# A change to a kernel

A Trainium2 kernel in raw Bass. Each change is traced through the code before it is run; then its result is given, and at the end why.

## The inputs

From the reference program:

~~~python
D_MODEL = 1024
BATCH = 1
SEQ = 512
DEPTH = 2
N_A = DEPTH // 2
N_B = DEPTH - N_A
POOL_WINDOWS = (2, 4, 8, 16)
N_POOL_GROUPS = len(POOL_WINDOWS)
GROUP_CH = D_MODEL // N_POOL_GROUPS
HEAD_DIM = 64
N_Q_HEADS = D_MODEL // HEAD_DIM
N_KV_HEADS = 4
Q_PER_KV = N_Q_HEADS // N_KV_HEADS
WINDOW = 128
BLOCK = 128
ROPE_THETA = 10000.0
ATTN_SCALE = 1.0 / math.sqrt(HEAD_DIM)
NEG_INF = -1e30
D_FF = 2816
CONV_WIDTH = 3
RMS_EPS = 1e-6
N_MIXERS = 2
N_A_LAYERS = (DEPTH + 1) // 2
N_B_LAYERS = DEPTH // 2
NORM_EPS = 1e-5
D_FF_2 = 4 * D_MODEL
N_MOD = 6
S5_WIDTH = D_MODEL
S5_GROUP = 16
S5_GROUPS = S5_WIDTH // S5_GROUP
S5_STATE = 64
S5_CHUNK = 128
S5_DT_MIN = 0.001
S5_DT_MAX = 0.1
M2_D_INNER = 2 * D_MODEL
M2_HEADDIM = 64
M2_HEADS = M2_D_INNER // M2_HEADDIM
M2_GROUPS = 4
M2_HPG = M2_HEADS // M2_GROUPS
M2_STATE = 128
M2_CONV = 4
M2_CHUNK = 128
M2_CONV_DIM = M2_D_INNER + 2 * M2_GROUPS * M2_STATE
M2_IN_DIM = M2_D_INNER + M2_CONV_DIM + M2_HEADS
M2_DT_MIN = 0.001
def setup_inputs(seed=0):
    out = dict(first_inputs(seed))
    for name, value in second_inputs(seed + 1).items():
        if name != "x":
            out[name + "_2"] = value
    return out
def setup_inputs(seed=0):
    import zlib
    import numpy as np
    out = dict(_drawn_inputs(seed))
    spreads = {}
    factors = {'ffn_conv_b': 3.481,
     'norm_mix_g_2': 5.718,
     'norm_mlp_g_2': 3.869,
     's5_lambda_re_2': 64.0,
     's5_lambda_im_2': 64.0,
     's5_log_dt_2': 64.0,
     's5_b_re_2': 64.0,
     's5_b_im_2': 64.0,
     's5_c_re_2': 64.0,
     's5_c_im_2': 64.0,
     's5_b_glu_2': 8.0,
     'm2_conv_b_2': 43.194,
     'm2_d_2': 52.16,
     'm2_norm_g_2': 25.917}
    for name, (base, spread) in spreads.items():
        noise = np.random.default_rng([zlib.crc32(name.encode()), seed]).standard_normal(out[name].shape)
        drawn = base * np.exp(spread * noise) if base else spread * noise
        out[name] = jnp.asarray(drawn.astype(out[name].dtype))
    for name, factor in factors.items():
        out[name] = (out[name] * factor).astype(out[name].dtype)
    return out
~~~

## The kernel

This version passes the check below. Parts that the changes do not touch are left out, as marked.

~~~python
from contextlib import ExitStack, contextmanager
import numpy as np
import concourse.bass as bass
from concourse import mybir
P = 128
T = 512
D = 1024
DC = D // P
FF = 2816
FC = FF // P
FH = FC // 2
MC = 4 * D // P
MH = MC // 2
DI = 2 * D
# ... lines 15 to 17 left out
NB = T // P
TILE = 16 * P
HALF = FH * P
EPS_A, EPS_B = 1e-6, 1e-5
# ... lines 22 to 71 left out
           "coef_re": (15, 0, 2, 4, 6), "coef_im": (16, 1, 3, 5, 7)}
M2_STEP = {name: k + 1 for names in (
    ("dt_copied", "a_exp", "dt_exp", "dt_ln", "acs_hi_done", "rows_copied", "cdec_done"),
    ("dt_abs", "dt_onep", "acs_done", "acs_split", "decay_arg"), ("rows_t", "alast_done")) for k, name in enumerate(names)}
START = {"mod_kept": 1, "xbc_done": 3}
POOL_SET = {name: k + 1 for k, name in enumerate(("ones", "planes", "s5", "rows180", "rows181"))}
def eight(name, n=8):
# ... lines 79 to 87 stand in the diff
    table, n = [], 0
    for pieces in [(8, 2), (8, 8, 8), (8, 2)] + [(8, 2)] * 4:
        for p in pieces:
            n += p
            table.append(n)
    return table[:-1] + [n - 1]
ADDS = norm_adds_table()
# ... lines 95 to 98 left out
    def after(self, k=1):
# ... lines 100 to 116 left out
def build(nc, weights, ada, c_row, vecs, consts, x_in, x_rows, pos_in, s5_b, s5_c, out):
# ... lines 118 to 136 left out
    tg, tv, gl = place("tg", 2 * T), place("tv", 2 * T), place("gl", 2 * T)
    sq, sqsum, rstd = place("sq", 2 * T), place("sqsum", T), place("rstd", T)
    vec, mod = place("vec", NV), place("mod", 2 * ADA)
    gain, rcol = place("gain", DC), place("rcol", NB)
    mod_at = place("mod_at", 2)
    ident, perm, ones = place("ident", P), place("perm", P), place("ones", P)
# ... lines 143 to 145 left out
    ada_w, cond = place("ada_w", TILE, offset=A0 + 56 * KB), place("cond", D, offset=A0 + 24 * KB)
    x_tok = place("x_tok", NB * D, offset=A0)
# ... lines 148 to 166 left out
    b_c, c_c = place("s5_b", D, offset=A0 + 12 * KB), place("s5_c", D, offset=A0 + 16 * KB)
    plane5 = [[place(f"plane{u}{k}", D, offset=A0 + (32 + 8 * u + 4 * k) * KB) for k in range(2)] for u in range(2)]
    prod5 = [place("prod5", D, offset=A0), place("prod5_next", D, offset=A0 + 56 * KB)]
    cross5 = [place("cross5", D, offset=A0 + 8 * KB), place("cross5_next", D, offset=A0 + 60 * KB)]
# ... lines 171 to 173 left out
    b_again = place("b_again", D, offset=A0 + 28 * KB)
    bt_re = place("bt_re", D, offset=S0 + 16 * KB)
    bt_im = [place("bt_im0", T, offset=A0 + 22 * KB), place("bt_im1", T, offset=A0 + 54 * KB)]
    table5 = [place("table5", D, offset=A0 + 24 * KB), gl, tg, tv]
    par5 = [place(f"par5{k}", PAR5, offset=A0 + 9 * k * KB) for k in range(4)]
    tab5 = [place(f"tab5{k}", D, offset=A0 + (36 + 4 * k) * KB) for k in range(3)]
# ... lines 180 to 183 left out
    decay5 = [sqsum, rstd]
    PLANES5 = 10
    par_dram = nc.dram_tensor("par5_dram", (DC * P, PAR5), f32, kind="Internal").ap()
    tab_dram = nc.dram_tensor("tab5_dram", (DC * P, D), f32, kind="Internal").ap()
# ... lines 188 to 227 left out
    ps = nc.psum_tensor("ps", [P, 8 * T], f32).__enter__()
    def bank(b, cols=T, p0=0, p1=P, off=0):
        return ps[p0:p1, b * T + off:b * T + off + cols]
    NORM, SUMS = 4, 6
    TH = T // 2
    KV_SUMS = 7
# ... lines 234 to 236 left out
    def halved(t, c, h):
        return t[:, c * T + h * TH:c * T + (h + 1) * TH]
    def spread(h):
        return bank(NORM + h, TH, off=h * TH)
# ... lines 241 to 260 left out
    def keys(t, j, off=0):
# ... lines 262 to 279 left out
    def sem(name):
        if name not in sems:
            sems[name] = nc.semaphore(name).__enter__()
        return sems[name]
# ... lines 284 to 295 left out
    sq_ready, sq_added, norm_sum_done, std_done = sem("sq_ready"), sem("sq_added"), sem("norm_sum"), sem("std_done")
# ... lines 297 to 311 left out
    def _(sp):
        tokens = lambda b: sp.dma_start(x_tok[:, b * D:(b + 1) * D], x_rows[b * P:(b + 1) * P, :]).then_inc(sem(f"tok_landed{b}"), 16)
# ... lines 314 to 381 left out
        for h, c, n in stores:
            sp.wait_ge(sem("y_ready"), h * DC + c + n)
            sp.dma_start(as3(out[:, c * T:(c + n) * T], n)[:, :, h * TH:(h + 1) * TH],
                         as3(chunk(x, c, n), n)[:, :, h * TH:(h + 1) * TH]).then_inc(sem("y_stored"), 16)
        sp.wait_ge(sem("y_stored"), 16 * len(stores))
    @block.tensor
    def _(pe):
# ... lines 389 to 391 left out
        def kept_busy(n, b=7, off=T - P):
            for _ in range(n):
                nc.tensor.matmul(bank(b, P, off=off), ones[:, :], ones[:, :], start=True, stop=True)
# ... lines 395 to 518 left out
        def norm_sum(h=None):
            pe.wait_ge(sq_added, ADDS[C["sum"].n])
            for b in range(NB)[blocks(h)]:
                last = nc.tensor.matmul(bank(SUMS, 1, off=b), sqsum[:, b * P:(b + 1) * P], ones[:, 0:1], start=True, stop=True)
            last.then_inc(norm_sum_done, 1)
            C["sum"].after()
        def norm_spread(h=None):
            pe.wait_ge(rstd_ready, C["spread"].after())
            for b in range(NB)[blocks(h)]:
                last = nc.tensor.matmul(bank(NORM + (h or 0), P, off=b * P), rcol[:, b:b + 1].broadcast_to([P, P]), ident[:, :],
                                        start=True, stop=True)
            last.then_inc(rstd_spread, 1)
        def start_sum(name, c):
            b0, col = START_SUM[name]
            pe.wait_ge(sem("start_act"), START_STEP[f"{name}_sq{c}"])
            nc.tensor.matmul(bank(b0, TH, off=col), ones[:, :], sq[:, c % 4 * TH:(c % 4 + 1) * TH], start=(c == 0),
                             stop=(c == DC - 1)).then_inc(sem("start_pe") if c < DC - 1 else norm_sum_done, 1)
        def start_col(name, n):
            b0, col = START_COL[name]
            h = int(name[1])
            pe.wait_ge(std_done, n)
            for b in range(2):
                last = nc.tensor.matmul(bank(b0, 1, off=col + b), rstd[0:1, h * TH + b * P:h * TH + (b + 1) * P], ident[0:1, 0:1], start=True, stop=True)
            last.then_inc(sem("start_pe"), 1)
        sum_of, spread_of = [lambda: norm_sum(0), lambda: norm_sum(1)], [lambda: norm_spread(0), lambda: norm_spread(1)]
        def mixer_sums(h, *chunks):
            for c in chunks:
                pe.wait_ge(sem("start_act"), START_STEP[f"s{h}_sq{c}"])
                for b in range(2):
                    o = c % 4 * TH + b * P
                    last = nc.tensor.matmul(bank(SUMS, 1, off=2 * h + b), gl[:, o:o + P], ones[:, 0:1], start=(c == b == 0), stop=(c == DC - 1 and b == 1))
                last.then_inc(norm_sum_done if c == DC - 1 else sem("start_pe"), 1)
        def second_norm():
            mixer_sums(0, *range(DC))
            kept_busy(4)
            spread_of[0]()
            sum_of[1]()
            kept_busy(4)
        def mixer_root():
            mixer_sums(1, 5, 6, 7)
            kept_busy(1)
            spread_of[1]()
            kept_busy(6, 0, TH)
        m1_sum = lambda c: lambda: start_sum("m1", c)
        x1_sum = lambda c: lambda: start_sum("x1", c)
        def x1_last():
# ... lines 565 to 568 left out
            kept_busy(6, 2 * (g.n % 2), TH)
        def late_sums(*chunks):
            for c in chunks:
                pe.wait_ge(sem("start_act"), START_STEP[f"e1_sq{c}"])
                for b in range(2):
                    o = c % 4 * TH + b * P
                    last = nc.tensor.matmul(bank(SUMS, 1, off=2 + b), sq[:, o:o + P], ones[:, 0:1], start=(c == b == 0), stop=(c == DC - 1 and b == 1))
                last.then_inc(norm_sum_done if c == DC - 1 else sem("start_pe"), 1)
        def late_root():
            late_sums(5, 6, 7)
            spread_of[1]()
            kept_busy(6, 2 * (g.n % 2), TH)
        FIRST_HALF = {(0, 0, 0): lambda: kept_busy(6, 2 * (g.n % 2), 0), **{(0, 0, c + 1): m1_sum(c) for c in range(7)}, (1, 0, 0): m1_sum(7), (1, 0, 1): lambda: start_col("m1", 3), (1, 0, 2): spread_of[1],
                      **{(1, 0, c + 3): x1_sum(c) for c in range(5)}, (0, 1, 0): x1_last}
# ... lines 583 to 589 left out
        GLU_IN = {(0, 0, 3): lambda: (kept_busy(5), sum_of[1]()), (0, 0, 6): spread_of[1]}
        def transposed5(s):
# ... lines 592 to 594 left out
            if n == 0:
                kept_busy(8, 6)
# ... lines 597 to 604 left out
        def ffn(layer, hb):
            ab = 2 * FH * layer
            name = f"ffn{layer}_in_a"
            in_pair((name, name), (2, 2), h_hi, h_lo, hb, LATE_HALF if layer else FIRST_HALF, by_rows=bool(layer))
# ... lines 609 to 618 left out
        pe.wait_ge(sem("pool_set"), POOL_SET["ones"])
# ... lines 620 to 622 left out
        for b in range(NB):
            pe.wait_ge(sem("start_dve"), START_STEP[f"band{b}"])
            n = BW if b < NB - 1 else P
            for c in range(DC):
                o = c // 2 * BW
                last = nc.tensor.matmul(bank(c, n, off=b * P), x_tok[:, b * D + c * P:b * D + (c + 1) * P], band_tok[b][:, o:o + n],
# ... lines 629 to 631 left out
        def mixed(grp, h, parts=(0, 1)):
# ... lines 633 to 635 left out
            elif grp < 3:
                pe.wait_ge(sem("start_dve"), START_STEP[f"w_lo{grp}"])
# ... lines 638 to 640 left out
            for m in parts:
                for k in range(2):
                    c = 2 * grp + k
                    pe.wait_ge(pool_d, c + 1)
                    last = products(bank(MIX_BANK[h][grp], TH, off=m * TH), (c * 2 + m) * P, halved(dd_hi, c, h), halved(dd_lo, c, h), k == 0, k == 1)
# ... lines 646 to 668 left out
        kept_busy(6)
        pe.wait_ge(sem("tables_landed"), 48)
        starts("kproj")
        def key_block(h, k):
# ... lines 673 to 675 left out
            for m in range(2):
                last = products(bank(2 + m, TH, off=h * TH), o + (m * DC + k) * P, halved(hi, k, h), halved(lo, k, h), k == 0, k == DC - 1)
            return last
        def value_block(h, k):
            hi, lo = KV_IN[h]
            w0 = ((g.n + 1) % 2) * TILE + k * 256
            for n in (2 * h, 2 * h + 1):
                t0, dst = k * T + n * P, bank(n % 2, 256, off=256 * h)
                nc.tensor.matmul(dst, hi[:, t0:t0 + P], w_hi[:, w0:w0 + 256], start=(k == 0), stop=False)
# ... lines 685 to 725 stand in the diff
            b0, lo = score_bank(j), 0 if n else P
            if j == 0:
                pe.wait_ge(sem("band_set"), 1)
                pe.wait_ge(sem("v_copied"), 1)
                pe.wait_ge(sem("k_copied"), 2)
            elif HELD <= j <= EARLY:
                pe.wait_ge(sem("o_hi"), j - HELD + 1)
# ... lines 733 to 747 left out
        def query_part(t, m, at={}):
            u = (g.n + t) % 2
            pe.wait_ge(w_split, 2 * (g.n + t) + m + 1)
            if t:
                pe.wait_ge(sem("rope_parts"), 2 * t + m + 1)
            for k in range(DC):
                if k in at:
                    at[k]()
                if t == m == 0:
                    pe.wait_ge(h_ready, H_AT["q"] + k + 1)
                last = products(bank(6 + m), u * TILE + (m * DC + k) * P, chunk(h_hi, k), chunk(h_lo, k), k == 0, k == DC - 1)
            last.then_inc(tile_done if m else sem("even_done"), 1)
# ... lines 760 to 768 left out
        def weighed(j):
            n, gkv = UNIT[j]
            first = 0 if n else 1
            if j == EARLY:
                pe.wait_ge(sem("rope_parts"), 10)
                kept_busy(9, output_bank(j), 0)
# ... lines 775 to 783 left out
        def output_part(t, m, h, b, slot, split_at={}, ks=range(DC), first=True, final=True, root_at={}):
            o = slot * TILE
            for k in ks:
# ... lines 787 to 790 left out
                last = products(bank(b, TH, off=m * TH), o + (m * DC + k) * P, halved(h_hi, k, h), halved(h_lo, k, h), first and k == 0, final and k == DC - 1)
# ... lines 792 to 796 left out
                pe.wait_ge(sem("oproj_read"), t)
            if t == lo == 0:
                pe.wait_ge(sem("o_split"), 6 + m)
            last = output_part(t, m, 0, 6, (g.n + t) % 2, {}, range(lo, hi), p != 1, p != 0)
            if m and hi == DC:
                last.then_inc(tile_done if t < 2 else sem("oproj_half"), 1)
        def keys_turned():
# ... lines 804 to 810 stand in the diff
        for s in range(2, 8):
            query_part(s // 2, s % 2)
            scores(s - 2)
            if s > 2:
                turned(s - 3)
            rope_part(6 + s % 2, chunk(tg, s % 2))
            if s > 3:
# ... lines 818 to 825 left out
        for j in range(EARLY + 1, UNITS):
# ... lines 827 to 829 left out
            if j == UNITS - 1:
                pe.wait_ge(sem("oproj_read"), 4)
                kept_busy(4, 6)
# ... lines 833 to 893 left out
        def glu_high(*chunks):
            if 0 in chunks:
# ... lines 896 to 900 left out
            for k in chunks:
# ... lines 902 to 906 left out
        def glu_low(*chunks):
            for k in chunks:
# ... lines 909 to 971 left out
        def rows_turned(s):
# ... lines 973 to 979 left out
            nc.tensor.matmul(bank(7, P), ones[0:32, :], alast[0:32, :], start=True, stop=True).then_inc(sem("m2_pe"), 1)
# ... lines 981 to 1113 left out
        def last_sum():
            pe.wait_ge(sq_added, ADDS[C["sum"].n])
            for b in (2, 3):
                nc.tensor.matmul(bank(SUMS, 1, off=b), sqsum[:, b * P:(b + 1) * P], ones[:, 0:1], start=(b == 2), stop=False)
            kept_busy(2)
            pe.wait_ge(sq_ready, ADDS[C["sum"].n] + 1)
            for b in (2, 3):
                last = nc.tensor.matmul(bank(SUMS, 1, off=b), halved(sq, 1, 1)[:, (b - 2) * P:(b - 1) * P], ones[:, 0:1], start=False, stop=(b == 3))
            last.then_inc(norm_sum_done, 1)
            C["sum"].after()
        last_sum()
        kept_busy(1)
        spread_of[1]()
    @block.scalar
    def _(act):
# ... lines 1129 to 1131 left out
        def split_hi(parts=(0, 1)):
# ... lines 1133 to 1139 left out
            for part in parts:
                o = u * TILE + part * TILE // 2
                nc.scalar.activation(w_hi[:, o:o + TILE // 2], raw[:, o:o + TILE // 2], ACT.Copy).then_inc(w_hi_done, 1)
# ... lines 1143 to 1163 left out
                step()
            for _ in range(left - 2 * n):
                step()
        def square(src, dst, **scaled):
            if C["sq"].n > 1:
                act.wait_ge(sq_added, C["sq"].now(1))
            nc.scalar.activation(dst, src, ACT.Square, **scaled).then_inc(sq_ready, 1)
# ... lines 1171 to 1180 stand in the diff
                square(chunk(x, c), chunk(sq, c % 2))
        def x_halves(h, *chunks):
            for c in chunks:
                act.wait_ge(x_ready, C["x"].after())
                square_half(x, c, h)
        def split_halves(h, chunks, dst, shift=None):
            for c in chunks:
# ... lines 1188 to 1190 left out
                nc.scalar.activation(halved(dst, c, h), tg[:, s * TH:(s + 1) * TH], ACT.Identity, bias=0.0 if shift is None else shift(c)).then_inc(h_hi_done, 1)
        def mixer_squares(h, *chunks):
            for c in chunks:
                act.wait_ge(x_ready, C["x"].after())
                if c >= 4:
                    act.wait_ge(sem("start_pe"), START_STEP[f"s{h}_sum{c - 4}"])
                nc.scalar.activation(gl[:, c % 4 * TH:(c % 4 + 1) * TH], halved(x, c, h), ACT.Square).then_inc(sem("start_act"), 1)
        def second_norm(f_half, eps, dst, shift=None):
            f_half(0, 0)
            f_half(1, 0)
            norm_std(EPS_A, 0)
# ... lines 1202 to 1210 left out
            norm_std(eps, 0)
            split_hi((0,))
            split_halves(0, range(4), dst, shift)
            norm_std(EPS_A, 1)
            split_halves(0, range(4, DC), dst, shift)
            split_hi((1,))
            mixer_squares(1, *range(DC))
            norm_std(eps, 1)
            split_halves(1, range(DC), dst, shift)
            g.after(2)
        def stream_hi(c, h):
            act.wait_ge(x_ready, C["x"].after())
            nc.scalar.activation(halved(KV_IN[h][0], c, h), halved(x, c, h), ACT.Identity, scale=v("kv_norm", c)).then_inc(h_hi_done, 1)
# ... lines 1224 to 1231 stand in the diff
            norm_std(EPS_A, 0)
            split_hi()
            stream_hi(0, 0)
            stream_squares(0, 0)
            f_half(0, 1)
            for c in (1, 2):
                stream_hi(c, 0)
# ... lines 1239 to 1242 left out
            f_half(1, 1)
            stream_hi(4, 0)
            stream_hi(5, 0)
            norm_std(EPS_A, 1)
            stream_hi(6, 0)
            stream_squares(0, 4)
            stream_hi(7, 0)
# ... lines 1250 to 1255 stand in the diff
            stream_hi(6, 1)
            stream_hi(7, 1)
            g.after(2)
        def single_norm(f_half, dst, shift, gate=None, second_first=False):
            f_half(0, 0)
            f_half(1, 0)
            norm_std(EPS_B, 0)
# ... lines 1263 to 1276 left out
            norm_std(EPS_B, 1)
# ... lines 1278 to 1288 left out
        def split_norm(dst, shift=None, at=None):
            for c in range(DC):
# ... lines 1291 to 1294 left out
                nc.scalar.activation(chunk(dst, c), chunk(tg, c % 2), ACT.Identity, bias=b).then_inc(h_hi_done, 1)
        def sv(k):
            return small[:, k * 32:(k + 1) * 32]
        def start_step(name, ins):
            ins.then_inc(sem("start_act"), 1)
            return START_STEP[name]
        act.wait_ge(sem("pool_set"), POOL_SET["ones"])
        nc.scalar.activation(tok_ss[:, NB:], ones[:, 0:1], ACT.Sqrt)
        for b in range(NB):
            act.wait_ge(sem(f"tok_landed{b}"), 16)
            at = start_step(f"sq{b}", nc.scalar.activation(sq[:, :], x_tok[:, b * D:(b + 1) * D], ACT.Square, accum_out=tok_ss[:, b:b + 1]))
            act.wait_ge(sem("start_act"), at)
            start_step(f"std{b}", nc.scalar.activation(rcol[:, b:b + 1], tok_ss[:, b:b + 1], ACT.Sqrt, bias=EPS_A, scale=1.0 / D))
        act.wait_ge(raw_landed[0], C["land0"].after(16))
        for grp in range(4):
            ins = nc.scalar.activation(w_hi[:, grp * T:(grp + 1) * T], raw[:, grp * T:(grp + 1) * T], ACT.Copy)
# ... lines 1311 to 1315 left out
        for c in range(DC):
            act.wait_ge(sem("start_pe"), START_STEP[f"d{c}"])
            nc.scalar.activation(chunk(dd_hi, c), bank(c), ACT.Identity, scale=v("mix_pre", c)).then_inc(sem("pool_dhi"), 1)
        def start_square(name, c, src, **scaled):
            if c >= 4:
                act.wait_ge(sem("start_pe"), START_STEP[f"{name}_sum{c - 4}"])
            start_step(f"{name}_sq{c}", nc.scalar.activation(sq[:, c % 4 * TH:(c % 4 + 1) * TH], src, ACT.Square, **scaled))
        def mixed_copy(grp):
            act.wait_ge(tile_done, grp + 1)
            for m in range(2):
                ins = nc.scalar.activation(halved(f, 2 * grp + m, 1), bank(MIX_BANK[1][grp], TH, off=m * TH), ACT.Identity,
                                           scale=v("pool_scale", 2 * grp + m))
            ins.then_inc(pool_out, 1)
        def start_std(name):
            b0, col = START_SUM[name]
            h = int(name[1])
            act.wait_ge(norm_sum_done, C["norm"].after())
            nc.scalar.activation(rstd[0:1, h * TH:(h + 1) * TH], bank(b0, TH, 0, 1, off=col), ACT.Sqrt, bias=EPS_A).then_inc(std_done, 1)
# ... lines 1334 to 1336 left out
        for grp in range(4):
            act.wait_ge(sem("start_pe"), START_STEP[f"mixed{grp}"])
            for m in range(2):
                start_square("m0", 2 * grp + m, bank(grp, TH, off=m * TH), scale=v("pool_scale", 2 * grp + m))
        start_std("m0")
        act.wait_ge(rstd_spread, 1)
        start_step("rstd_copied", nc.scalar.activation(halved(sqsum, 0, 0), spread(0), ACT.Copy))
# ... lines 1344 to 1371 left out
        def decay_functions():
            act.wait_ge(sem("s5_angles"), 1)
            nc.scalar.activation(sv(6), sv(1), ACT.Exp)
            nc.scalar.activation(sv(7), sv(4), ACT.Tanh, scale=0.5)
            nc.scalar.activation(sv(8), sv(3), ACT.Sin)
            nc.scalar.activation(sv(9), sv(3), ACT.Sin, scale=0.5).then_inc(sem("s5_funcs"), 1)
        def rope_sines(s):
            if s == 5:
                act.wait_ge(sem("angles"), 1)
                nc.scalar.activation(cosT[:, :], sinT[:, :], ACT.Sin, scale=0.5).then_inc(sem("half_sin"), 1)
                nc.scalar.activation(chunk(tv, 1), sinT[:, :], ACT.Sin).then_inc(sem("full_sin"), 1)
        def ffn(layer):
            wcol, bcol = 3 * 2 * FC * layer, 2 * FC * layer
            hidden = Count()
            def conv_glu(u):
                j = hidden.now()
                for m, t in ((0, tg), (1, tv)):
                    nc.scalar.activation(chunk(t, u), bank(2 * u + m), ACT.Identity,
                                         scale=v("conv_w", j + (wcol + 2 * 2 * FC + m * FC)),
                                         bias=v("conv_b", j + (bcol + m * FC))).then_inc(conv_pre, 1)
                split_hi()
                act.wait_ge(gate_conv, C["conv"].after())
                nc.scalar.activation(chunk(gl, u), chunk(tg, u), ACT.Gelu_apprx_tanh).then_inc(gelu_done, 1)
                act.wait_ge(prod_done, C["prod"].after())
                nc.scalar.activation(chunk(a_hi, slot.now()), chunk(gl, u), ACT.Copy).then_inc(a_hi_done, 1)
# ... lines 1397 to 1399 left out
            def copy_out(u):
                nc.scalar.activation(chunk(f, out_chunk.now()), bank(2 * u), ACT.Copy).then_inc(acc_free["act"], 1)
# ... lines 1402 to 1412 left out
            def transposed5(s):
# ... lines 1414 to 1420 left out
                nc.scalar.activation(bt_re[:, :], ps[:, 6 * T:8 * T], ACT.Copy).then_inc(sem("b5_copied"), 1)
                act.wait_ge(sem("bt_psum"), 2 * n + 2)
                for k in range(2):
                    ins = nc.scalar.activation(bt_im[k][:, :], bank(4 + k), ACT.Copy)
# ... lines 1425 to 1431 left out
            def tables5(s):
                for j in ((0, 1), (2, 3), (4,), (5,), (6,), (7,))[s]:
# ... lines 1434 to 1436 left out
                    nc.scalar.activation(cos, sin, ACT.Sin, scale=3.1415925).then_inc(sem("half5"), 1)
                    nc.scalar.activation(sin, sin, ACT.Sin, scale=6.283185)
# ... lines 1439 to 1441 left out
                    nc.scalar.activation(cos, cos, ACT.Identity, scale=-2.0, bias=1.0).then_inc(sem("table5"), 1)
# ... lines 1443 to 1459 left out
                stream_norm(f_half)
        ffn(0)
        rope_done, qraw = sem("rope_done"), sem("qraw")
        def query_hi(*chunks):
            for c in chunks:
                nc.scalar.activation(chunk(h_hi, c), chunk(x, c), ACT.Identity, scale=v("mix_pre", 8 + c)).then_inc(h_hi_done, 1)
        act.wait_ge(sem("kv_half"), 1)
# ... lines 1467 to 1474 stand in the diff
            nc.scalar.activation(key_raw(m), bank(2 + m), ACT.Copy).then_inc(qraw, 1)
        g.after()
        act.wait_ge(tile_done, tile_at(g.n))
        act.wait_ge(rstd_ready, C["norm"].n)
        for n in range(NB):
            ins = nc.scalar.activation(v_tok[:, (n + 1) * 256:(n + 2) * 256], bank(n % 2, 256, off=256 * (n // 2)), ACT.Identity, scale=rcol[:, n:n + 1])
        ins.then_inc(sem("v_copied"), 1)
# ... lines 1482 to 1485 left out
        nc.scalar.activation(unit_r[:, :], ident[:, :], ACT.Copy)
        nc.scalar.activation(band_r[:, :], masks[:, 256:512], ACT.Copy).then_inc(sem("band_set"), 1)
        def exps(j):
# ... lines 1489 to 1494 left out
            for hh in range(4):
                o = (j % 2) * 1024 + hh * 256 + lo
                nc.scalar.activation(s_sb[:, o:o + 256 - lo], bank(b0 + hh // 2, 256 - lo, off=256 * (hh % 2) + lo), ACT.Exp, scale=0.125,
                                     bias=mx[:, b + 4 + hh:b + 5 + hh], accum_out=mx[:, b + 12 + hh:b + 13 + hh])
            nc.scalar.activation(mx[:, b + 16:b + 20], mx[:, b + 8:b + 12], ACT.Exp).then_inc(sem("exp_done"), 1)
        def query_raw(t, m):
# ... lines 1501 to 1506 left out
            nc.scalar.activation(chunk(tg, m), bank(6 + m), ACT.Copy).then_inc(qraw, 1)
        def copy_weights(j):
# ... lines 1509 to 1515 left out
            nc.scalar.activation(p_t[:, (j % 2) * 1024 + lo:(j % 2) * 1024 + 1024], ps[:, b0 * T + lo:(b0 + 2) * T], ACT.Copy).then_inc(sem("pt_copied"), 1)
        def output_hi(j):
            act.wait_ge(sem("o_done"), j + 1)
            nc.scalar.activation(head_block(h_hi, j), as3(bank(output_bank(j), 256), 2), ACT.Copy).then_inc(sem("o_hi"), 1)
        def output_held(j):
            act.wait_ge(sem("o_done"), j + 1)
            nc.scalar.activation(held(j), as3(bank(output_bank(j), 256), 2), ACT.Copy).then_inc(sem("o_hi"), 1)
        def held_hi(j):
            act.wait_ge(sem("o_hi"), j + 1)
            nc.scalar.activation(head_block(h_hi, j), held(j), ACT.Copy).then_inc(sem("o_hi"), 1)
        def take(t, h, b):
            for m in range(2):
                square(bank(b, TH, off=m * TH), halved(sq, m, h))
            for m in range(2):
                ins = nc.scalar.activation(halved(f, 2 * t + m, h), bank(b, TH, off=m * TH), ACT.Copy)
# ... lines 1531 to 1536 left out
        for m in range(2):
            act.wait_ge(rope_done, m + 1)
            for half in range(2):
                dst0 = (2 * m + half) * (P + T) + P
                for to in range(2):
                    ins = nc.scalar.activation(kdup[64 * to:64 * to + 64, dst0:dst0 + T],
                                               sq[64 * half:64 * half + 64, m * T:(m + 1) * T], ACT.Copy)
# ... lines 1544 to 1576 left out
        norm_std(EPS_A, 0)
# ... lines 1578 to 1582 left out
        norm_std(EPS_A, 0)
# ... lines 1584 to 1592 left out
        norm_std(EPS_A, 1)
        for c in range(DC):
            act.wait_ge(x_ready, C["x"].after())
            if c < 4:
                act.wait_ge(norm_sum_done, C["norm"].n)
            else:
                act.wait_ge(sem("start_pe"), START_STEP[f"e1_sum{c - 4}"])
            nc.scalar.activation(sq[:, c % 4 * TH:(c % 4 + 1) * TH], halved(x, c, 1), ACT.Square).then_inc(sem("start_act"), 1)
        norm_std(EPS_A, 1)
# ... lines 1602 to 1610 left out
        def decays5(j):
# ... lines 1612 to 1614 left out
            nc.scalar.activation(as3(decay5[j % 2][:, :], 4)[:, :, 1:], row, ACT.Copy).then_inc(sem("decay_set"), 1)
        def feature5(m):
# ... lines 1617 to 1622 left out
            nc.scalar.activation(by_token(chunk(f, m)), in_order(bank(m if m < 4 else m % 2)), ACT.Copy).then_inc(sem("u_ready"), 1)
        def kernels5(j):
# ... lines 1625 to 1627 left out
            for i in range(4):
                rows = slice(32 * i, 32 * i + 32)
                nc.scalar.activation(as3(k5[j % 2], Q5)[rows, :, rows], as3(bank(2 + (j + 1) % 2, P, 32 * i, 32 * i + 32), Q5),
                                     ACT.Copy).then_inc(sem("k5_copied"), 1)
# ... lines 1632 to 1634 left out
        def hi5(j):
            act.wait_ge(sem("y5_read"), j + 1)
            nc.scalar.activation(chunk(h_hi, j), chunk(f, j), ACT.Copy).then_inc(h_hi_done, 1)
# ... lines 1638 to 1661 left out
        def glu(u, first=None):
            j, b = oc.now(), 2 * u if first is None else first
            nc.scalar.activation(chunk(tg, u), bank(b), ACT.Identity, bias=v("b_glu", j)).then_inc(sem("glu_pre"), 1)
            nc.scalar.activation(chunk(tv, u), bank(b + 1), ACT.Sigmoid, bias=v("b_glu", j + DC)).then_inc(sem("glu_pre"), 1)
# ... lines 1666 to 1674 left out
        def gate_half(t, h):
# ... lines 1676 to 1680 left out
            nc.scalar.activation(halved(gl, u, h), bank(2 * u, TH, off=h * TH), ACT.Identity, bias=v("b_glu", j)).then_inc(sem("glu_pre"), 1)
            nc.scalar.activation(halved(tv, u, h), bank(2 * u + 1, TH, off=h * TH), ACT.Sigmoid, bias=v("b_glu", j + DC)).then_inc(sem("glu_pre"), 1)
# ... lines 1683 to 1687 left out
        def mlp(layer):
            ar = Count(4 * FH + 2 * MH * layer)
            rsq = Count(2 * MH * layer)
            def relu(u):
# ... lines 1692 to 1694 left out
                for t in (tg, tv):
                    act.wait_ge(sem("relu_sq"), rsq.after())
                    nc.scalar.activation(chunk(a_hi, hc.now()), chunk(t, u), ACT.Copy).then_inc(a_hi_done, 1)
# ... lines 1698 to 1728 left out
        nc.scalar.activation(dt_v, bank(2 * (g.n % 2), T, 0, 32), ACT.Identity, bias=v("dt_bias", 0, 32)).then_inc(sem("m2_act"), 1)
# ... lines 1730 to 1732 left out
        def conv_silu(u):
            act.wait_ge(sem("xbc_done"), xd.now(2))
            for m, t in ((0, tg), (1, tv)):
                nc.scalar.activation(chunk(t, u), bank(2 * u + m), ACT.Identity, scale=v("m2_conv_w", xc.now() + (3 * XC + m)),
                                     bias=v("m2_conv_b", xc.now() + m)).then_inc(conv_pre, 1)
            split_hi()
            act.wait_ge(gate_conv, gc.after())
            nc.scalar.activation(chunk(xbc, xc.now()), chunk(tg, u), ACT.Silu).then_inc(sem("xbc_done"), 1)
# ... lines 1741 to 1744 left out
        def softplus_parts(s):
            if s == 0:
                act.wait_ge(sem("m2_dve"), M2_STEP["dt_abs"])
                nc.scalar.activation(dt_e, dt_z, ACT.Exp, scale=-1.0).then_inc(sem("m2_act"), 1)
# ... lines 1749 to 1751 left out
        def decay_parts(s):
            if s == 0:
                act.wait_ge(sem("m2_dve"), M2_STEP["acs_done"])
                nc.scalar.activation(acs_part[0], acs_row, ACT.Copy).then_inc(sem("m2_act"), 1)
            elif s == 2:
# ... lines 1757 to 1759 left out
                nc.scalar.activation(dt_t[:, :], bank(6, P, off=P), ACT.Copy).then_inc(sem("m2_act"), 1)
            elif s == 3:
# ... lines 1762 to 1764 left out
                nc.scalar.activation(cdec[:, :], bank(7, P), ACT.Exp, scale=float(D)).then_inc(sem("m2_act"), 1)
# ... lines 1766 to 1768 left out
        def last_taps():
            act.wait_ge(tile_done, tile_at(g.now()))
            for m, b in enumerate(LAST_X_BANKS):
                nc.scalar.activation(chunk(x_taps, m), bank(b), ACT.Identity, scale=v("m2_conv_w", xc.n + (3 * XC + m)),
                                     bias=v("m2_conv_b", xc.n + m)).then_inc(conv_pre, 1)
# ... lines 1774 to 1779 left out
        def bc_copy(i):
# ... lines 1781 to 1784 left out
            nc.scalar.activation(bc_tok[:, :], bank(7, 2 * P), ACT.Copy).then_inc(sem("bc_copied"), 1)
        def below(i, a):
# ... lines 1787 to 1790 left out
            nc.scalar.activation(lm, bank(6), ACT.Relu, scale=-1.0).then_inc(sem("below"), 1)
        def decays(i, a, made=False):
# ... lines 1793 to 1796 left out
            nc.scalar.activation(lm, lm, ACT.Exp, scale=-1.0).then_inc(sem("exps"), 1)
        def gate_tanh(i):
# ... lines 1799 to 1805 left out
            nc.scalar.activation(z_gate[:, :], bank(4), ACT.Tanh, scale=0.5).then_inc(sem("tanh_done"), 1)
# ... lines 1807 to 1809 left out
        def y_features(i):
# ... lines 1811 to 1814 left out
            for q_ in range(4):
                ins = nc.scalar.activation(y_scaled[:, q_ * P:(q_ + 1) * P], bank(3, P, off=q_ * P), ACT.Identity,
                                           scale=v("m2_norm", 4 * grp + q_))
            ins.then_inc(sem("yn_done"), 1)
            act.wait_ge(sem("yn_done"), i + 1)
            nc.scalar.activation(y_block(a_hi, i), as3(y_scaled[:, :], 4), ACT.Copy).then_inc(sem("y_hi"), 1)
# ... lines 1821 to 1858 left out
    def _(dve):
# ... lines 1860 to 1910 left out
        def rstd_of(h=None):
            dve.wait_ge(std_done, C["norm"].after())
            nc.vector.reciprocal(rcol[:, blocks(h)], rcol[:, blocks(h)]).then_inc(rstd_ready, 1)
# ... lines 1914 to 1939 left out
        def post_halves(h, chunks, gains, src=None, ready=None, rstd_all=None):
            steps = []
            for i in range(len(chunks) + 1):
# ... lines 1943 to 1947 left out
                if i:
                    xc = halved(x, chunks[i - 1], h)
                    dve.wait_ge(dve_step, steps[i - 1])
                    nc.vector.tensor_tensor(xc, xc, halved(f, chunks[i - 1], h), ADD).then_inc(x_ready, 1)
# ... lines 1952 to 2056 left out
        for b in range(NB):
            dve.wait_ge(sem("start_act"), START_STEP[f"std{b}"])
            dve.wait_ge(dve_step, mark(nc.vector.reciprocal(rcol[:, b:b + 1], rcol[:, b:b + 1])))
# ... lines 2060 to 2064 left out
        def pool_w_lo(grp):
            if grp < 3:
                dve.wait_ge(sem("start_act"), START_STEP[f"w_hi{grp}"])
# ... lines 2068 to 2084 left out
        def start_rstd(name):
# ... lines 2086 to 2088 left out
            dve.wait_ge(sem("start_pe"), START_STEP[f"{name}_col"])
            nc.vector.reciprocal(rcol[:, 2 * h:2 * h + 2], bank(b0, 2, off=col)).then_inc(rstd_ready, 1)
        start_rstd("m0")
        rstd_on_all()
        dve.wait_ge(sem("start_act"), START_STEP["rstd_copied"])
# ... lines 2094 to 2282 left out
        def ffn(layer):
# ... lines 2284 to 2347 left out
                    tiles(f"ffn{layer}_out_b", add_out, (out_chunk, 1), splits="last", then=more_turns5 if layer else constants5, last=2)
            def add_half(t, h):
                free, u = evacuated(t, h)
                d = halved(f, 6 + t, h)
                nc.vector.tensor_tensor(d, d, bank(2 * u, TH, off=h * TH), ADD).then_inc(free, 1)
# ... lines 2353 to 2503 left out
        def turn_out(j):
# ... lines 2505 to 2512 left out
            nc.vector.tensor_tensor(blocks4(tg), on_both(sin), blocks4(v), MUL).then_inc(sem("turned_out"), 1)
        def join_out(j):
            t = t5[j % 2]
            dve.wait_ge(sem("turned_out"), j + 1)
            nc.vector.tensor_tensor(t[:, 0:T], t[:, 0:T], tg[:, T:2 * T], SUB).then_inc(sem("t_re"), 1)
            nc.vector.tensor_tensor(t[:, T:2 * T], t[:, T:2 * T], tg[:, 0:T], ADD).then_inc(sem("t_im"), 1)
# ... lines 2519 to 2549 left out
        def glu(u):
# ... lines 2551 to 2553 left out
            nc.vector.scalar_tensor_tensor(xx, chunk(tg, u), mod[:, bass.ds(oc.now() + 16, 1)], xx, MUL, ADD).then_inc(acc_free["dve"], 1)
# ... lines 2555 to 2564 left out
        def mlp(layer):
# ... lines 2566 to 2588 left out
            def residual_half(t, h):
                free, u = evacuated(t, h)
                xx, at = halved(x, 6 + t, h), ADA * layer + 46 + t
                nc.vector.scalar_tensor_tensor(xx, bank(2 * u, TH, off=h * TH), mod[:, at:at + 1], xx, MUL, ADD).then_inc(free, 1)
            if layer == 0:
                single_norm(residual_half, lambda c: gain[:, c:c + 1], lambda c: mod[:, ADA + c:ADA + c + 1])
            else:
# ... lines 2596 to 2608 left out
                for c, n in ((0, 4), (4, 2), (6, 2)):
                    on_all = spread(1).rearrange("p (o t) -> p o t", o=1).broadcast_to([P, n, TH])
                    second = lambda t: as3(chunk(t, c, n), n)[:, :, TH:T]
                    nc.vector.tensor_tensor(second(x), second(f), on_all, MUL).then_inc(sem("y_ready"), n)
# ... lines 2613 to 2669 left out
        def decay_parts(s):
# ... lines 2671 to 2673 left out
            elif s == 2:
                dve.wait_ge(sem("m2_act"), M2_STEP["rows_copied"])
                dve.wait_ge(sem("m2_pe"), M2_STEP["alast_done"])
                nc.vector.scalar_tensor_tensor(decay[:, :], bank(7, P), float(D), acs_t[:, :], MUL, SUB).then_inc(sem("m2_dve"), 1)
# ... lines 2678 to 2780 left out
        def residual_half(t, h):
            free, u = evacuated(t, h)
            xx = halved(x, 6 + t, h)
            nc.vector.scalar_tensor_tensor(xx, bank(2 * u, TH, off=h * TH), mod[:, ADA + 22 + t:ADA + 23 + t], xx, MUL, ADD).then_inc(free, 1)
# ... lines 2785 to 2787 left out
    def _(gp):
# ... lines 2789 to 2791 left out
        def zero(done, cols=slice(0, T)):
            if done:
                gp.wait_ge(norm_sum_done, done)
            gp.memset(sqsum[:, cols], 0.0).then_inc(sq_zero, 1)
# ... lines 2796 to 2817 left out
        def single_adds(second=(6, 7)):
# ... lines 2819 to 2910 left out
        gp.wait_ge(norm_sum_done, C["norm"].n)
# ... lines 2912 to 3124 left out
~~~

## The check

Each version is built for the chip and then run in the instruction-level simulator with its race detector on. The run must end, and the outputs must be finite and agree with the reference within bounds. A version can fail by a data race, a semaphore race, a deadlock, NaN or inf, wrong values, a read of memory that it has not written, or a refusal by the build. The simulator fills memory that was never written with NaN and refuses most reads of bytes that still belong to an earlier tile.

## Change 1, to the kernel above

~~~diff
--- before.py
+++ after.py
@@ -79,9 +79,9 @@
     return tuple(f"{name}{c}" for c in range(n))
 START_STEP = {name: k + 1 for names in (
     ("sq0", "std0", "sq1", "std1", "sq2", "std2", "sq3", "std3", "w_hi0", "w_hi1", "w_hi2")
-    + eight("m0_sq") + ("rstd_copied",) + eight("x0_sq") + eight("m1_sq") + eight("x1_sq") + eight("k0_sq") + eight("k1_sq") + eight("e1_sq") + eight("s0_sq") + eight("s1_sq"),
+    + eight("m0_sq") + ("rstd_copied",) + eight("x0_sq") + eight("m1_sq") + eight("x1_sq") + eight("k0_sq") + ("k0_part",) + eight("k1_sq") + ("k1_part",) + eight("e1_sq") + eight("s0_sq") + eight("s1_sq"),
     eight("d") + eight("mixed", 3) + eight("m0_sum", 4) + ("mixed3", "m0_sum4", "m0_sum5", "m0_sum6", "m0_col")
-    + eight("x0_sum", 7) + ("x0_col",) + eight("m1_sum", 7) + ("m1_col",) + eight("x1_sum", 7) + ("x1_col",) + eight("k0_sum") + eight("k1_sum", 7) + eight("e1_sum", 7) + eight("s0_sum", 7) + eight("s1_sum", 7),
+    + eight("x0_sum", 7) + ("x0_col",) + eight("m1_sum", 7) + ("m1_col",) + eight("x1_sum", 7) + ("x1_col",) + ("k0_batch0", "k0_batch1", "k1_batch0", "k1_batch1") + eight("e1_sum", 7) + eight("s0_sum", 7) + eight("s1_sum", 7),
     eight("band", 4) + eight("w_lo", 3)) for k, name in enumerate(names)}
 FULL, FA, FB, XA, XB = "full", "fa", "fb", "xa", "xb"
 def norm_adds_table():
@@ -685,41 +685,50 @@
                 nc.tensor.matmul(dst, hi[:, t0:t0 + P], w_lo[:, w0:w0 + 256], start=False, stop=False)
                 last = nc.tensor.matmul(dst, lo[:, t0:t0 + P], w_hi[:, w0:w0 + 256], start=False, stop=(k == DC - 1))
             return last
-        def stream_sums(h, *chunks):
-            for c in chunks:
-                pe.wait_ge(sem("start_act"), START_STEP[f"k{h}_sq{c}"])
-                for b in range(2):
-                    o = c % 4 * TH + b * P
-                    last = nc.tensor.matmul(bank(KV_SUMS, 1, off=2 * h + b), tg[:, o:o + P], ones[:, 0:1],
-                                            start=(h == c == b == 0), stop=(h == b == 1 and c == DC - 1))
-                last.then_inc(norm_sum_done if h and c == DC - 1 else sem("start_pe"), 1)
+        def stream_batch(h, second):
+            pe.wait_ge(sem("start_act"), START_STEP[f"k{h}_sq{4 * second + 3}"])
+            if h and not second:
+                pe.wait_ge(sem("start_act"), START_STEP["k0_part"])
+            for i in range(4):
+                last = nc.tensor.matmul(bank(KV_SUMS, TH, 32 * i, 32 * i + 32), ones[:, 0:32], tg[:, i * TH:(i + 1) * TH], start=not second, stop=bool(second))
+            last.then_inc(sem("start_pe"), 1)
+        def stream_col(h):
+            pe.wait_ge(sem("start_act"), START_STEP[f"k{h}_part"])
+            for b in range(2):
+                o = h * TH + b * P
+                last = nc.tensor.matmul(bank(KV_SUMS, 1, off=TH + 2 * h + b), sqsum[:, o:o + P], ones[:, 0:1], start=True, stop=True)
+            if h:
+                last.then_inc(norm_sum_done, 1)
         pe.wait_ge(w_split, 2 * (g.n + 1))
         for k in range(4):
             if k == 3:
                 kept_busy(3)
             key_block(0, k)
-        stream_sums(0, 0, 1, 2, 3)
+        stream_batch(0, 0)
+        kept_busy(2, SUMS, TH)
         sum_of[1]()
         pe.wait_ge(w_split, 2 * (g.n + 2))
         pe.wait_ge(acc_free["dve"], freed["dve"]["kproj"])
         for k in range(4):
             value_block(0, k)
         for k in range(4, DC):
-            if k == 7:
+            if k == 6:
                 spread_of[1]()
             key_block(0, k)
             last = value_block(0, k)
         last.then_inc(sem("kv_half"), 1)
-        stream_sums(0, 4, 5, 6, 7)
+        stream_batch(0, 1)
         for k in range(6):
+            if k == 2:
+                stream_col(0)
             key_block(1, k)
             value_block(1, k)
-        stream_sums(1, 0, 1, 2, 3)
+        stream_batch(1, 0)
         key_block(1, 6)
         key_block(1, 7).then_inc(tile_done, 1)
         value_block(1, 6)
         value_block(1, 7).then_inc(tile_done, 1)
-        stream_sums(1, 4, 5, 6, 7)
+        stream_batch(1, 1)
         g.after(2)
         def scores(j):
             n, gkv = UNIT[j]
@@ -804,7 +813,7 @@
             pe.wait_ge(sem("angles"), 2)
             rope_part(4, key_raw(0))
             rope_part(5, key_raw(1))
-        query_part(0, 0, {7: norm_spread})
+        query_part(0, 0, {2: lambda: stream_col(1), 7: norm_spread})
         query_part(0, 1, {2: keys_turned})
         rope_part(6, chunk(tg, 0))
         rope_part(7, chunk(tg, 1))
@@ -1171,10 +1180,10 @@
             C["sq"].after()
         def square_half(src, c, h):
             square(halved(src, c, h), halved(sq, c % 2, h))
-        def norm_std(eps, h=None, scale=1.0, sums=SUMS):
+        def norm_std(eps, h=None, scale=1.0, sums=SUMS, off=0):
             act.wait_ge(norm_sum_done, C["norm"].after())
             b = blocks(h)
-            nc.scalar.activation(rcol[:, b], bank(sums, b.stop - b.start, off=b.start), ACT.Sqrt, bias=eps, scale=scale).then_inc(std_done, 1)
+            nc.scalar.activation(rcol[:, b], bank(sums, b.stop - b.start, off=off + b.start), ACT.Sqrt, bias=eps, scale=scale).then_inc(std_done, 1)
         def x_squares():
             for c in range(DC):
                 act.wait_ge(x_ready, C["x"].after())
@@ -1224,8 +1233,11 @@
         def stream_squares(h, *chunks):
             for c in chunks:
                 if h or c >= 4:
-                    act.wait_ge(sem("start_pe"), START_STEP[f"k{h}_sum{c - 4}" if c >= 4 else f"k0_sum{c + 4}"])
+                    act.wait_ge(sem("start_pe"), START_STEP[f"k{h}_batch0" if c >= 4 else "k0_batch1"])
                 nc.scalar.activation(tg[:, c % 4 * TH:(c % 4 + 1) * TH], halved(x, c, h), ACT.Square).then_inc(sem("start_act"), 1)
+        def stream_part(h):
+            act.wait_ge(sem("start_pe"), START_STEP[f"k{h}_batch1"])
+            nc.scalar.activation(halved(sqsum, 0, h), bank(KV_SUMS, TH), ACT.Copy).then_inc(sem("start_act"), 1)
         def stream_norm(f_half):
             f_half(0, 0)
             f_half(1, 0)
@@ -1250,6 +1262,7 @@
             stream_squares(0, 5, 6, 7)
             stream_hi(0, 1)
             stream_hi(1, 1)
+            stream_part(0)
             for c in range(2, 6):
                 stream_hi(c, 1)
                 stream_squares(1, c - 2)
@@ -1467,8 +1480,9 @@
         query_hi(0, 1, 2, 3, 4)
         stream_squares(1, 4, 5, 6, 7)
         split_hi()
+        stream_part(1)
         query_hi(5)
-        norm_std(EPS_A, sums=KV_SUMS)
+        norm_std(EPS_A, scale=D / 32.0, sums=KV_SUMS, off=TH)
         query_hi(6, 7)
         act.wait_ge(tile_done, tile_at(g.n))
         for m in range(2):
~~~

### Trace

1. The diff, hunk by hunk.
- `START_STEP`: `start_act` gains `k0_part` and `k1_part`. On `start_pe`, 15 `k*_sum` names give way to four `k*_batch*` names.
- PE: `stream_sums` is replaced by `stream_batch` (bank 7, columns 0:256, four quadrants, `ones[:, 0:32]` against `tg`) and `stream_col` (bank 7, columns 256 to 259, from `sqsum`). `kept_busy(2, SUMS, TH)` is added on bank 6, and `spread_of[1]` moves from k=7 to k=6.
- PE: `stream_col(1)` is placed at k=2 of `query_part(0, 0)`.
- ACT: `norm_std` gains `off`.
- ACT: the waits of `stream_squares` are renamed, and the new `stream_part` copies bank 7 into `sqsum`.
- ACT: `stream_part(0)` follows `stream_hi(1, 1)`.
- ACT: `stream_part(1)` follows `split_hi()`, and `norm_std` takes `scale=D / 32.0, off=TH`.

2. Counts. ACT now increments `start_act` in the order k0_sq0..7, k0_part, k1_sq0..3, k1_sq4..7, k1_part, then the `e1` squares. `stream_part(0)` stands after `stream_squares(0, 5, 6, 7)` and before `stream_squares(1, 0)`, which matches the table. PE increments `start_pe` four times: batch (0,0), (0,1), (1,0), (1,1). `norm_sum_done` still rises once, now in `stream_col(1)`. The tables agree.

3. Shapes and operands. Each batch matmul has a stationary [128, 32], a moving [128, 256] and an output of 32 partitions by 256 fp32, starting at partition 0, 32, 64 or 96. The Trainium skill, "TensorE: Matmul & The Clock Gate", allows column tiles at those four starts. Columns 0:256 and 256:260 lie inside one 512-column bank. Whether the builder has a further check here, the Trainium skill does not say.

4. Accumulation bits. The Trainium skill, "PSUM — Partial Sum Buffer", states that a start matmul clears the bits, not the data, of the whole bank on the quadrants it writes. Does any start fall between the two batches of a half?
- Batch (0,0) starts each quadrant separately, so the four groups are independent. Between it and (0,1) stand `kept_busy(2, 6, TH)`, `sum_of[1]` (bank 6), `spread_of[1]` (bank 5) and key and value blocks (banks 0 to 3). `kept_busy(3)` on bank 7 precedes batch (0,0).
- `stream_col(0)` comes after (0,1) and before (1,0), where no group is open.
- Between (1,0) and (1,1) only banks 0 to 3 are written.
- Columns 256, 257 from `stream_col(0)` lose their bits at (1,0) and keep their data.

No group is broken.

5. Values. `start_std` and the old `norm_std` use scale 1.0 with `ones` as the summing operand, and line 980's reader undoes `ones` by `float(D)`, so `ones` holds 1/D. After both batches quadrant i holds (sq_i + sq_{i+4})/D on 32 partitions. `stream_col` sums 128 partitions times 1/D, giving 32·mean/D. The scale D/32 restores the mean. `off=TH` with blocks 0:4 reads columns 256:260, which are `TH + 2*h + b`. The arithmetic closes.

6. `tg` reuse. Squares (0,4..7) wait on `k0_batch0`, (1,0..3) on `k0_batch1`, (1,4..7) on `k1_batch0`. Each batch waits for square 3 or 7 of its half. Ordered both ways.

7. Deadlock? Batch (0,0) needs k0_sq3, which lies in lines 1239 to 1242, left out; the old `stream_sums(0, 0, 1, 2, 3)` needed the same value at the same place. `stream_squares(0, 4)` follows `stream_hi(6, 0)` on ACT, so moving `spread_of[1]` ahead of `key_block(0, 6)` needs only `norm_std(EPS_A, 1)`, issued before `stream_hi(6, 0)`, and the DVE reciprocal. `stream_part(0)` needs batch (0,1), which needs `stream_hi(7, 0)` and k0_sq7, both earlier on ACT. `stream_col(0)` at k=2 needs k0_part, which precedes `stream_hi(2, 1)`. `stream_part(1)` needs batch (1,1), behind key and value blocks (1,7), whose inputs come earlier. `stream_col(1)` needs k1_part; `query_hi(5)` follows it and is needed at k=5. No cycle appears.

8. Bank 7 between PE and ACT.
- `stream_part(0)` reads after `k0_batch1`. The next PE writes, `stream_col(0)` and batch (1,0), both wait for `k0_part`.
- `stream_part(1)` reads after `k1_batch1`. PE meanwhile writes bank 6 in `query_part(0, 0)`, and `stream_col(1)` waits for `k1_part`.
- `norm_std` reads after `norm_sum_done`. The next write, `query_part(0, 1)`, follows `norm_spread`, which waits on `rstd_ready`, itself behind `std_done`.

These are closed.

9. `kept_busy(2, SUMS, TH)` writes bank 6, columns 256:384. Does it collide with ACT's `norm_std(EPS_A, 0)`, which reads bank 6? It is issued after the wait on k0_sq3. The squares of the first half read `x` chunks made after that root, and `stream_squares(0, 0)` stands behind `norm_std(EPS_A, 0)` in ACT's strict FIFO queue. The next ACT read, `norm_std(EPS_A, 1)`, waits on `sum_of[1]`, a later matmul, and matmuls complete in program order. No overlap is left.

10. `sqsum` as new scratch, first half. `stream_part(0)` writes columns 0:256. The last printed reader is `norm_sum(0)` on PE, ahead of batch (0,1), so that read is complete. The other writers in this stretch are GpSimd's `zero(done, cols)`, a `memset(sqsum[:, cols], 0.0)` after `gp.wait_ge(norm_sum_done, done)`, and the adds counted by `sq_added`. When does GpSimd zero `sqsum` for the next norm? `zero` takes a count of `norm_sum_done` and nothing else. The only increments in this stretch are `sum_of[0]`, `sum_of[1]` and the one ending the key-value sums. Before the change that last sum did not touch `sqsum`.

11. The two cases. If the next zero waits on the count from `sum_of[0]` or `sum_of[1]`, it may run at any time after that, and nothing printed orders it against ACT's write or PE's read in `stream_col`: ACT waits only on `start_pe`, PE only on `start_act`, and the diff adds no wait on `sq_zero`. If it waits on the count now given by `stream_col(1)`, it follows both reads, since `stream_col(0)` is the earlier matmul, and both ACT writes.

12. Which case holds? The calls of `zero` are in left-out lines. One printed GpSimd line, `gp.wait_ge(norm_sum_done, C["norm"].n)` near line 2911, shows GpSimd waiting on the running norm count outside `zero`, and `norm_std(..., sums=KV_SUMS)` advances that count on ACT. The diff keeps the increment of `norm_sum_done` on the last `sqsum` reader rather than on batch (1,1). With the increment there, any GpSimd wait on that count stays behind the new reads. The adds of the previous norm are complete, because `sum_of[1]` waited on `sq_added`. The later adds wait for squares from `take`, which ACT issues after `norm_std`. The printed lines show no unordered access; the position of the zero is not printed.

13. Space: no new buffer is placed. The removed block carried waits on each k_sq value; the batch waits on values 3 and 7 cover them.

14. Weighing. Counts, bits, scale, bank 7 and bank 6 all close on printed lines. No fault is certain. The possible one is a data race on `sqsum` between GpSimd's memset and `stream_part` or `stream_col`, and it depends on left-out calls. A refusal of the partition-96 output is less likely. The riskiest new access is the ACT write into `sqsum`; it is closed against PE by the `k{h}_batch1` and `k{h}_part` waits, and against GpSimd only if its zero waits on `last.then_inc(norm_sum_done, 1)` in `stream_col(1)` or is otherwise ordered. The forecast is a pass, held with moderate confidence.

Verdict before the run: it passes the check (chance of passing: 57 in 100).

### Result

The version passed the check. It also gave the right result on a Trainium2 chip.

## Why change 1 passed

A near version failed with a data race:

~~~text
PsumBankConflict: PSUM bank conflict (core 0): Activation READ(ps) and the earlier PE WRITE(ps) both use PSUM bank 6, partitions 0-31, and nothing orders them: the earlier instruction is PE instruction #1995 and engine Activation is only synchronized with PE instructions through #1993.
Prior Instruction I-2459 :  PE Matmult out=[dt.float32@ps_set+3328:[[4096, 128], [1, 128]]] in=[dt.float32@ones_71_set:[[128, 128], [1, 128]], dt.float32@ones_71_set:[[128, 128], [1, 128]]] start_tensor_calc=True stop_tensor_calc=True tile_size=(128, 128) tile_position=(0, 0) 
[cut]
~~~

From that version to this one:

~~~diff
--- before.py
+++ after.py
@@ -706,6 +706,6 @@
             key_block(0, k)
         stream_batch(0, 0)
+        kept_busy(2, SUMS, TH)
         sum_of[1]()
-        kept_busy(2, SUMS, TH)
         pe.wait_ge(w_split, 2 * (g.n + 2))
         pe.wait_ge(acc_free["dve"], freed["dve"]["kproj"])
~~~

The tightest place is bank 6, where the change adds two filler matmuls. `kept_busy(2, SUMS, TH)` carries no wait and no increment. ACT's `norm_std(EPS_A, 1)` reads bank 6 after `act.wait_ge(norm_sum_done, ...)`, and that count comes from `last.then_inc(norm_sum_done, 1)` in `norm_sum`. The increment covers only matmuls issued up to that one. Matmuls start and end in program order, so the fillers placed before `sum_of[1]()` are finished when ACT reads.

The near version has the two lines swapped. Its message names a matmul of `ones` by `ones` writing at `ps_set+3328`, which is 6·512 + 256: bank 6, offset `TH`, 128 columns. ACT is synchronized through #1993 and the writer is #1995, two later, which fits the second filler. The reader is not named, but #1993 is then the last matmul of `sum_of[1]`, whose increment releases `norm_std(EPS_A, 1)`, the read of columns 2:4. Those columns are disjoint from 256:384, but the rule, in the message and in the Trainium skill, "PSUM — Partial Sum Buffer", goes by bank and quadrant: two engines there at once raise a collision error on trn2. No chip run of the near version is shown.

Against the earlier read, `norm_std(EPS_A, 0)`, the fillers are held by the k0_sq3 wait in `stream_batch(0, 0)`.

The trace in hindsight. Step 9 decided it: it set the fillers against both ACT reads of bank 6 and closed the second because `sum_of[1]` is the later matmul, the order the near version breaks. One detail of step 4 is false: column 256 loses its bit earlier, at the second matmul of `stream_col(0)`, which also has `start=True`; only column 257 loses it at batch (1,0). The data stay either way, so the step's conclusion holds. Step 14 ranked the `sqsum` write as the riskiest access; the fault shown lay in bank 6. Steps 10 to 12 rested on left-out calls of `zero`, step 7 on the left-out place of k0_sq3, and step 5 inferred that `ones` holds 1/D. The pass shows no race reported on `sqsum`, no deadlock, a correct `D / 32.0` scale, and a build that accepts the partition-96 output; it does not show which line orders GpSimd's zero.

To carry over. When a filler matmul without an increment is added to a PSUM bank that another engine reads, check that it is issued before the matmul whose increment releases the next reader, and after a wait that covers the previous reader. Disjoint columns in the same bank and quadrant give no protection.
